# A change to a kernel

A Trainium2 kernel in Tile for eight cores. Each change is traced through the code before it is run; then its result is given, and at the end why.

## The inputs

From the reference program:

~~~python
D_MODEL = 1024
BATCH = 1
SEQ = 512
DEPTH = 1
GRID_W = 64
CTX_LEN = 256
N_ADA = 6
HG_HEADS = 8
HG_DK = 128
HG_DV = 128
HG_CHUNK = 64
CONV_CH = 1024
CONV_K = 31
ATT_HEADS = 8
ATT_KV_HEADS = 4
ATT_GROUP = ATT_HEADS // ATT_KV_HEADS
HEAD_DIM = 128
ROPE_THETA = 10000.0
Q_BLOCK = 128
PEER_HEADS = 8
PEER_NKEYS = 128
PEER_EXPERTS = PEER_NKEYS * PEER_NKEYS
PEER_DQ = 256
PEER_TOPK = 16
PEER_BLOCK = 128
N_BRANCH = 3
EPS = 1e-6
ALPHA = (2 * DEPTH) ** 0.25
BETA = (8 * DEPTH) ** -0.25
IN_SPLITS = (
    ('hg_q', HG_HEADS * HG_DK),
    ('hg_f_fwd', HG_HEADS * HG_DK),
    ('hg_f_bwd', HG_HEADS * HG_DK),
    ('hg_i', HG_HEADS * HG_DV),
    ('hg_g', HG_HEADS * HG_DV),
    ('conv_glu', 2 * CONV_CH),
    ('att_q', ATT_HEADS * HEAD_DIM),
    ('att_k', ATT_KV_HEADS * HEAD_DIM),
    ('att_v', ATT_KV_HEADS * HEAD_DIM),
    ('merge_gate', N_BRANCH * D_MODEL),
)
IN_WIDTH = sum(w for _, w in IN_SPLITS)
_first_inputs = setup_float32
~~~

The reference program's inputs, by name, type and shape, before any split over the cores:

~~~text
x: bfloat16 [1, 512, 1024]
c: bfloat16 [1, 1024]
ctx: bfloat16 [1, 256, 1024]
c_ctx: bfloat16 [1024]
w_ada: bfloat16 [1, 1024, 6144]
b_ada: bfloat16 [1, 6144]
w_in: bfloat16 [1, 1024, 12288]
hg_lb_logits: bfloat16 [1, 2, 1024]
hg_norm_g: bfloat16 [1, 128]
w_hg_o: bfloat16 [1, 1024, 1024]
conv_dw: bfloat16 [1, 31, 1024]
conv_b: bfloat16 [1, 1024]
conv_ln_g: bfloat16 [1, 1024]
conv_ln_b: bfloat16 [1, 1024]
w_conv_o: bfloat16 [1, 1024, 1024]
att_qn_g: bfloat16 [1, 128]
att_kn_g: bfloat16 [1, 128]
w_att_o: bfloat16 [1, 1024, 1024]
w_out: bfloat16 [1, 1024, 1024]
ln1_g: bfloat16 [1, 1024]
ln1_b: bfloat16 [1, 1024]
peer_wq: bfloat16 [1, 1024, 2048]
peer_k1: bfloat16 [1, 128, 128]
peer_k2: bfloat16 [1, 128, 128]
peer_u: bfloat16 [1, 16384, 1024]
peer_v: bfloat16 [1, 16384, 1024]
ln2_g: bfloat16 [1, 1024]
ln2_b: bfloat16 [1, 1024]
~~~

## The kernel

This version passes the check below. Parts that the changes do not touch are left out, as marked.

~~~python
import numpy as np
import ml_dtypes
from concourse import mybir
import concourse.bass as bass
from concourse.masks import make_identity
from concourse.kernels.custom_comms.mesh import tile_mesh_allgather_device, tile_mesh_alltoall_device
BF = mybir.dt.bfloat16
F32 = mybir.dt.float32
U32 = mybir.dt.uint32
A = mybir.AluOpType
AF = mybir.ActivationFunctionType
AX = mybir.AxisListType
EX = ("core_a", "core_b", "hbm")
GROUPS = [list(range(8))]
EPS = 1e-6
ALPHA = 2.0 ** 0.25
TINY = float(np.finfo(np.float32).tiny)
def input_shard_spec():
    return {"peer_u": (None, EX, None), "peer_v": (None, EX, None)}
def _bf(a):
    return np.ascontiguousarray(a).astype(ml_dtypes.bfloat16)
def _level_masks():
    s = np.arange(128)[:, None]
    t = np.arange(128)[None, :]
    out = [(s == t)]
    for lv in range(7):
        n = 1 << lv
        out.append((s // (2 * n) == t // (2 * n)) & (s // n != t // n))
    return _bf(np.stack(out, 1).astype(np.float32))
def _rope_tables():
    t = np.arange(512)
    inv = 10000.0 ** (-np.arange(32, dtype=np.float64) / 32)
    ang = np.concatenate([(t // 64)[:, None] * inv, (t % 64)[:, None] * inv], -1)
    cos = np.repeat(np.cos(ang), 2, axis=-1)
    sin = np.repeat(np.sin(ang), 2, axis=-1)
    sin[:, 0::2] *= -1
    f = lambda a: np.ascontiguousarray(a.reshape(4, 128, 128).transpose(1, 0, 2)).astype(np.float32)
    return f(cos), f(sin)
def _select_rows():
    p, c, m = np.ogrid[:128, :4, :64]
    return _bf(((p % 16 == m // 4) & (m % 4 == c)).astype(np.float32))
def _quarter_mean():
    p = np.arange(64)
    return ((p[:, None] // 4 == p[None, :] // 4) * 0.25).astype(np.float32)
def _iota_tokens():
    return _bf(np.broadcast_to(np.arange(128, dtype=np.float32)[None, :, None], (128, 128, 8)))
def kernel(tc, ins, outs):
    nc = tc.nc
    V, S, P, T, Q = nc.vector, nc.scalar, nc.gpsimd, nc.tensor, nc.sync
    from contextlib import ExitStack
    est = ExitStack()
    cp = est.enter_context(tc.sbuf_pool(name="consts", bufs=1))
    big = est.enter_context(tc.sbuf_pool(name="big", bufs=1))
    ps = est.enter_context(tc.psum_pool(name="ps", bufs=1))
    def bt(kb, shape, dt, name, bufs=1):
        return big.tile(shape, dt, name=name, tag=name, offset=int(kb * 1024), bufs=bufs)
    def pt(tag, shape, dt=F32, bufs=1):
        return ps.tile(shape, dt, name=tag, tag=tag, bufs=bufs)
    def ag(out, src, stream=None):
        tile_mesh_allgather_device(tc, out, src, "R p f -> S p R f", replica_groups=GROUPS, stream=stream)
    ring = [0]
    def mm_tile():
        ring[0] += 1
        return one_tile() if ring[0] % 3 else fill_tile()
    def one_tile():
        return pt("mm", [128, 512], F32, 2)
    def fill_tile(dt=F32):
        return ps.tile([128, 1024 if dt == BF else 512], dt, name="fill", tag="fill", bufs=1)
    def tr_tile(dt=BF):
        return ps.tile([128, 1024 if dt == BF else 512], dt, name="tr", tag="tr", bufs=2)
    def after(a, b):
        tc.add_manual_dep(a.ins, b.ins.name, mybir.DependencyInfo(mybir.DependencyClass.Sync, mybir.DependencyReason.DATA))
    def sc_tile():
        return pt("sc", [128, 512], F32, 2)
    pid = Q.partition_id()
    rr = Q.snap(pid)
    kv = Q.snap(pid // 2)
    r0 = Q.snap(pid * 128)
    t0 = Q.snap(pid * 64)
    c0 = Q.snap(pid // 2 * 256)
    k0 = Q.snap(pid % 2 * 4)
    idb = cp.tile([128, 128], BF, name="idb")
    idf = cp.tile([128, 128], F32, name="idf")
    make_identity(nc, idf[:])
    V.tensor_copy(idb[:], idf[:])
    mhalf = cp.tile([128, 64], F32, name="mhalf")
    V.memset(mhalf[:], -0.5)
    onesb = cp.tile([128, 128], BF, name="onesb")
    V.memset(onesb[:], 1.0)
    wj = [cp.tile([128, 8, 128], BF, name=f"wj{j}") for j in range(3)]
    adaB = cp.tile([128, 8, 4], F32, name="adaB")
    cols1 = cp.tile([128, 16], F32, name="cols1")
    cols2 = cp.tile([128, 35], F32, name="cols2")
    k1T = cp.tile([128, 128], BF, name="k1T")
    k2T = cp.tile([128, 128], BF, name="k2T")
    selr = cp.tile([128, 4, 64], BF, name="selr")
    qmean = cp.tile([64, 64], F32, name="qmean")
    epsc = cp.tile([128, 1], F32, name="epsc")
    V.memset(epsc[:], EPS)
    iot16 = cp.tile([128, 16], BF, name="iot16")
    xl = cp.tile([64, 1024], BF, name="xl")
    thg = [cp.tile([128, 512], BF, name=f"thg{j}") for j in range(3)]
    p1 = tc.sbuf_pool(name="p1", bufs=1)
    w1 = p1.__enter__()
    rowsc = w1.tile([16, 128], BF, name="rowsc")
    rows1 = w1.tile([16, 128], BF, name="rows1")
    rows2 = w1.tile([35, 128], BF, name="rows2")
    def rows_bcast(dst, cols, n, m=128):
        for j in range(n):
            T.transpose(dst[0:m, j * 128:(j + 1) * 128], cols[:, j:j + 1].to_broadcast([128, m]), idf[:])
    def rsqrt(dst, src, n, parts=128):
        P.tensor_tensor(dst, src, mhalf[0:parts, 0:n], A.pow)
    xn = bt(0, [128, 6, 1024], BF, "xn")
    dg = bt(32, [128, 31, 128], BF, "dg")
    xT = bt(44, [128, 8, 768], BF, "xT")
    wtok = bt(56, [128, 8, 4, 128], BF, "wtok")
    wsec = {n: bt(64 + 2 * i, [128, 8, 128], BF, "w_" + n) for i, n in enumerate(("ff", "fb", "q", "g", "ca", "cg"))}
    for n, kb in (("m0", 40), ("m1", 42)):
        wsec[n] = bt(kb, [128, 8, 128], BF, "w_" + n)
    wsec["m2"] = bt(24, [128, 8, 128], BF, "w_m2")
    wa = bt(82, [128, 6, 8, 128], BF, "wa")
    sl = lambda ap: ap.rearrange("(k p) -> k p", p=128)
    S.dma_start(out=rowsc[0:8, :], in_=sl(ins["c"][0]))
    S.dma_start(out=rowsc[8:16, :], in_=sl(ins["c_ctx"][:]))
    wada = ins["w_ada"][0].rearrange("(k p) (j n) -> p j k n", p=128, n=1024)
    def load_ada(j):
        return Q.dma_start(out=wa[:, j, :, :], in_=wada[:, j, :, bass.ds(r0, 128)])
    cr = ins["ctx"][0].rearrange("(a p) d -> p a d", p=128)
    xr = ins["x"][0].rearrange("(a p) d -> p a d", p=128)
    S.dma_start(out=xn[:, 0:2, 0:512], in_=cr[:, :, 0:512])
    adaR = bt(140, [128, 8, 16], F32, "adaR")
    ada1 = bt(140.5, [128, 16], F32, "ada1")
    abias = bt(140.75, [128, 2, 2, 2, 2], F32, "abias")
    rowsb = bt(141, [10, 128], BF, "rowsb")
    colsb = bt(141.5, [128, 10], F32, "colsb")
    wa01 = wa[:, 0:2].rearrange("p j k n -> p j (k n)").rearrange("p j (k n) -> p j k n", n=256)
    for j in range(2):
        Q.dma_start(out=wa01[:, j], in_=wada[:, j, bass.ds(k0, 4), bass.ds(c0, 256)])
    bada = ins["b_ada"][0].rearrange("(j n) -> j n", n=1024)
    for j in range(2):
        Q.dma_start(out=rowsb[6 + 2 * j:8 + 2 * j, :], in_=bada[j, bass.ds(c0, 256)].rearrange("(b n) -> b n", b=2))
    Q.dma_start(out=rowsb[0:6, :], in_=bada[:, bass.ds(r0, 128)])
    S.dma_start(out=rows1[0:8, :], in_=sl(ins["ln1_g"][0]))
    S.dma_start(out=rows1[8:16, :], in_=sl(ins["ln1_b"][0]))
    S.dma_start(out=xn[:, 2:6, 0:512], in_=xr[:, :, 0:512])
    Q.dma_start(out=rows2[0:31, :], in_=ins["conv_dw"][0][:, bass.ds(r0, 128)])
    Q.dma_start(out=rows2[31:32, :], in_=ins["conv_b"][:, bass.ds(r0, 128)])
    Q.dma_start(out=rows2[32:33, :], in_=ins["conv_ln_g"][:, bass.ds(r0, 128)])
    Q.dma_start(out=rows2[33:34, :], in_=ins["conv_ln_b"][:, bass.ds(r0, 128)])
    S.dma_start(out=rows2[34:35, :], in_=ins["hg_norm_g"][0:1, :])
    ET = mybir.EngineType
    man = tc.manual_schedule(engines={ET.PE, ET.DVE, ET.Activation})
    man.__enter__()
    tp = tr_tile()
    T.transpose(tp[:, 0:16], rowsc[:], idb[0:16, 0:16])
    colsc = w1.tile([128, 16], F32, name="colsc")
    V.tensor_copy(colsc[:], tp[:, 0:16])
    csig = w1.tile([128, 16], F32, name="csig")
    S.activation(csig[:], colsc[:], AF.Sigmoid)
    cT = w1.tile([128, 8, 2], BF, name="cT")
    for i in range(2):
        V.tensor_tensor(cT[:, :, i], csig[:, 8 * i:8 * i + 8], colsc[:, 8 * i:8 * i + 8], A.mult)
    tp = tr_tile()
    T.transpose(tp[:, 0:10], rowsb[:], idb[0:10, 0:10])
    V.tensor_copy(colsb[:], tp[:, 0:10])
    for b in range(2):
        for j in range(2):
            V.tensor_scalar(abias[:, b, :, j, :], colsb[:, 6 + 2 * j + b:7 + 2 * j + b].unsqueeze(2).to_broadcast([128, 2, 2]), float(j), 0.5, A.add, A.mult)
    bcol = w1.tile([128, 6], F32, name="bcol")
    V.tensor_copy(bcol[:, 2:6], colsb[:, 2:6])
    V.tensor_scalar(bcol[:, 4:5], bcol[:, 4:5], 1.0, None, A.add)
    pa = mm_tile()
    pav = pa[:, 0:16].rearrange("p (b h j c) -> p b h j c", b=2, h=2, j=2)
    cTh = cT[:].rearrange("p (h k) c -> p h k c", h=2)
    for j in range(2):
        for b in range(2):
            for k in range(4):
                T.matmul(pav[:, b, :, j, :], wa01[:, j, k, 128 * b:128 * b + 128], cTh[:, :, k, :], start=k == 0, stop=k == 3)
    ada1_done = V.tensor_tensor(ada1[:], pa[:, 0:16], abias[:].rearrange("p b h j c -> p (b h j c)"), A.add)
    tile_mesh_allgather_device(tc, adaR[:], ada1[:], "R p f -> S p R f", replica_groups=GROUPS)
    adaA = w1.tile([128, 8, 4], F32, name="adaA")
    adv = adaR[:].rearrange("p (s h) (b g f) -> p s h b g f", h=2, b=2, g=2)
    V.tensor_tensor(adaA[:].rearrange("p (s b) f -> p s b f", b=2), adv[:, :, 0, :, 0, :], adv[:, :, 1, :, 1, :], A.add)
    tp = tr_tile()
    T.transpose(tp[:, 0:16], rows1[:], idb[0:16, 0:16])
    V.tensor_copy(cols1[:], tp[:, 0:16])
    def hold(**kw):
        after(Q.dma_start(**kw), ada1_done)
    hold(out=xn[:, 0:2, 512:1024], in_=cr[:, :, 512:1024])
    hold(out=xn[:, 2:6, 512:1024], in_=xr[:, :, 512:1024])
    win = ins["w_in"][0].rearrange("(k p) (c n) -> p k c n", p=128, n=128)
    def load_in(dst, blk):
        after(Q.dma_start(out=dst, in_=win[:, :, bass.ds(blk, 1), :].rearrange("p k c n -> p k (c n)")), ada1_done)
    load_in(wsec["ff"][:], rr + 8)
    load_in(wsec["fb"][:], rr + 16)
    load_in(wsec["q"][:], rr)
    load_in(wtok[:, :, 0, :], rr + 24)
    load_in(wtok[:, :, 1, :], kv + 68)
    load_in(wtok[:, :, 2, :], kv + 64)
    load_in(wtok[:, :, 3, :], rr + 56)
    masks = bt(117, [128, 8, 128], BF, "masks")
    hold(out=masks[:], in_=nc.inline_tensor(_level_masks(), name="lvmask")[:])
    cosT = bt(128, [128, 4, 128], F32, "cosT")
    sinT = bt(130, [128, 4, 128], F32, "sinT")
    c_np, s_np = _rope_tables()
    gq = w1.tile([128, 128], BF, name="gq")
    gk = w1.tile([128, 128], BF, name="gk")
    hold(out=cosT[:], in_=nc.inline_tensor(c_np, name="ropec")[:])
    hold(out=sinT[:], in_=nc.inline_tensor(s_np, name="ropes")[:])
    hold(out=gq[:], in_=ins["att_qn_g"][0:1, :].to_broadcast([128, 128]))
    hold(out=gk[:], in_=ins["att_kn_g"][0:1, :].to_broadcast([128, 128]))
    load_in(wsec["cg"][:], rr + 48)
    load_in(wsec["ca"][:], rr + 40)
    for j in range(2, 6):
        after(load_ada(j), ada1_done)
    load_in(wsec["g"][:], rr + 32)
    kn = w1.tile([128, 2, 128], BF, name="kn")
    hold(out=kn[:, 0, :], in_=ins["peer_k1"][0])
    hold(out=kn[:, 1, :], in_=ins["peer_k2"][0])
    for j in range(3):
        load_in(wsec[f"m{j}"][:], rr + (72 + 8 * j))
    for j, n in enumerate(("w_hg_o", "w_conv_o", "w_att_o")):
        hold(out=wj[j][:], in_=ins[n][0].rearrange("(k p) n -> p k n", p=128)[:, :, bass.ds(r0, 128)])
    hold(out=xl[:], in_=ins["x"][0][bass.ds(t0, 64), :])
    hold(out=selr[:], in_=nc.inline_tensor(_select_rows(), name="selrows")[:])
    hold(out=qmean[:], in_=nc.inline_tensor(_quarter_mean(), name="qmeanm")[:])
    hold(out=iot16[:], in_=nc.inline_tensor(_bf(np.tile(np.arange(16, dtype=np.float32), (128, 1))), name="iota16")[:])
    wout = bt(96, [128, 8, 1024], BF, "wout")
    wor = ins["w_out"][0].rearrange("(k p) n -> p k n", p=128)
    def wout_load():
        for i in range(2):
            hold(out=wout[:, 4 * i:4 * i + 4, :], in_=wor[:, 4 * i:4 * i + 4, :])
    wqr = ins["peer_wq"][0].rearrange("(k p) n -> p k n", p=128)
    wqk = {}
    def wq_load(*ks, gate=None):
        for k in ks:
            wqk[k] = bt(64 + 4 * k, [128, 2048], BF, f"wqk{k}")
            after(Q.dma_start(out=wqk[k][:], in_=wqr[:, k, :]), gate or ada1_done)
    wq_load(3)
    xparts = ((1, slice(0, 256)), (0, slice(256, 768)))
    coef = lambda k, c: (adaA[:, k, 2 + c:3 + c], adaA[:, k, c:c + 1])
    def mod(eng, dst, src, k, c):
        sc_, sh_ = coef(k, c)
        if eng is S:
            S.activation(dst, src, AF.Identity, bias=sh_, scale=sc_)
        else:
            eng.tensor_scalar(dst, src, sc_, sh_, A.mult, A.add)
    xtp = {}
    def x_tr(k):
        xtp[k] = tr_tile() if k % 4 < 2 else ps.tile([128, 1024], BF, name="mm", tag="mm", bufs=2)
        for a in range(6):
            T.transpose(xtp[k][:, a * 128:(a + 1) * 128], xn[:, a, k * 128:(k + 1) * 128], idb[:])
    for k in range(8):
        x_tr(k)
        for c, sl_ in xparts[::-1]:
            mod(S if k % 2 else V, xT[:, k, sl_], xtp[k][:, sl_], k, c)
    tp = tr_tile()
    T.transpose(tp[:, 0:35], rows2[:], idb[0:35, 0:35])
    V.tensor_copy(cols2[:], tp[:, 0:35])
    V.tensor_scalar(cols2[:, 32:35], cols2[:, 32:35], 0.5, None, A.mult)
    cdw = w1.tile([128, 31], F32, name="cdw")
    V.tensor_scalar(cdw[:], cols2[:, 0:31], 0.5, None, A.mult)
    dgi = [0]
    def dgs(n):
        for i in range(dgi[0], min(31, dgi[0] + n)):
            V.tensor_scalar(dg[:, i, :], idb[:], cdw[:, i:i + 1], None, A.mult)
        dgi[0] = min(31, dgi[0] + n)
    def dgs_act(n):
        for i in range(dgi[0], min(31, dgi[0] + n)):
            S.activation(dg[:, i, :], idb[:], AF.Copy, scale=cdw[:, i:i + 1])
        dgi[0] = min(31, dgi[0] + n)
    def feat(w, o, ks, ctx=False):
        lo, n = (0, 256) if ctx else (256, 512)
        for k in ks:
            T.matmul(o[:, 0:n], w[:, k, :], xT[:, k, lo:lo + n], start=k == 0, stop=k == 7)
    FF = [bt(120 + 3 * i, [128, 768], F32, n) for i, n in enumerate(("Ff", "Fb"))]
    KK = [w1.tile([128, 768], BF, name=n) for n in ("Kf", "Kb")]
    TT = {}
    def tprod(lv, d):
        src = TT[lv - 1, d] if lv else FF[d][:, 256:768]
        if lv >= 8:
            return
        v2 = src.rearrange("p (n two) -> p n two", two=2)
        t2 = w1.tile([128, 512 >> (lv + 1)], F32, name=f"T{d}_{lv}")
        V.tensor_tensor(t2[:], v2[:, :, 0], v2[:, :, 1], A.mult)
        TT[lv, d] = t2[:]
    def forget_post(d, o, ctx):
        lo, m = (0, 256) if ctx else (256, 512)
        S.activation(KK[d][:, lo:lo + m], o[:, 0:m], AF.Sigmoid, scale=-1.0)
        S.activation(FF[d][:, lo:lo + m], o[:, 0:m], AF.Sigmoid)
        V.tensor_scalar(FF[d][:, lo:lo + m], FF[d][:, lo:lo + m], TINY, None, A.max)
    all8 = range(8)
    o1 = mm_tile()
    feat(wsec["ff"], o1, all8)
    dgs(12)
    forget_post(0, o1, False)
    o2 = mm_tile()
    feat(wsec["fb"], o2, all8)
    tprod(0, 0)
    dgs(6)
    forget_post(1, o2, False)
    o3 = mm_tile()
    feat(wsec["q"], o3, all8)
    kd = w1.tile([128, 512], BF, name="kd", tag="b512", bufs=3)
    V.tensor_tensor(kd[:], KK[0][:, 256:768], KK[1][:, 256:768], A.add)
    tprod(0, 1)
    qsg = w1.tile([128, 512], F32, name="qsg", tag="f512", bufs=3)
    qs = w1.tile([128, 512], BF, name="qs")
    S.activation(qsg[:], o3[:], AF.Sigmoid)
    o4 = mm_tile()
    feat(wsec["ff"], o4, all8, True)
    V.tensor_tensor(qs[:], qsg[:], o3[:], A.mult)
    Qd = [bt(126 + i, [128, 512], BF, n) for i, n in enumerate(("Qf", "Qb"))]
    for d in range(2):
        V.tensor_tensor(Qd[d][:], qs[:], FF[d][:, 256:768], A.mult)
    forget_post(0, o4, True)
    o5 = mm_tile()
    feat(wsec["fb"], o5, all8, True)
    forget_post(1, o5, True)
    wq_load(0)
    vv = w1.tile([128, 6, 256], BF, name="vv")
    vi, va = vv[:, :, 0:128], vv[:, :, 128:256]
    QK = bt(0, [128, 10, 128], F32, "QK")
    r1 = bt(5, [128, 8, 128], F32, "r1")
    r2 = bt(9, [128, 8, 128], F32, "r2")
    QR = bt(13, [128, 10, 128], BF, "QR")
    CG = bt(16, [128, 8, 128], F32, "CG")
    SG = bt(20, [128, 8, 128], F32, "SG")
    ss = w1.tile([128, 20], F32, name="ss")
    junk = w1.tile([128, 128], BF, name="junk")
    fills, posts = [], []
    def add_fill(pe, post=None):
        fills.append((pe, post))
    def run_fill(n):
        for _ in range(n):
            if fills:
                pe, post = fills.pop(0)
                pe()
                if post:
                    posts.append(post)
    def run_posts():
        todo = posts[:]
        posts.clear()
        for p_ in todo:
            p_()
    def tok_item(a):
        box = {}
        n = 384 if a < 2 else 512
        def half(ks):
            if 0 in ks:
                box["o"] = mm_tile()
            for k in ks:
                T.matmul(box["o"][:, 0:n], xT[:, k, a * 128:(a + 1) * 128], wtok[:, k, 0:n // 128, :].rearrange("p c n -> p (c n)"), start=k == 0, stop=k == 7)
        def post():
            o = box["o"]
            if a < 2:
                V.tensor_copy(QK[:, 8 + a, :], o[:, 256:384])
            else:
                V.tensor_copy(QK[:, 0:8, :].rearrange("p (c a) n -> p c a n", c=2)[:, ::-1, a - 2, :], o[:, 256:512].rearrange("p (c n) -> p c n", c=2))
            S.copy(vv[:, a, :], o[:, 0:256])
            for i in (8 + a,) if a < 2 else (a + 2, a - 2):
                S.activation(junk[:], QK[:, i, :], AF.Square, accum_out=ss[:, i:i + 1])
        add_fill(lambda: half(range(4)))
        add_fill(lambda: half(range(4, 8)), post)
    def feat_item(name, post):
        box = {}
        def half(ks):
            if 0 in ks:
                box["o"] = one_tile() if name == "g" else mm_tile()
            feat(wsec[name], box["o"], ks)
        add_fill(lambda: half(range(4)))
        add_fill(lambda: half(range(4, 8)), lambda: post(box["o"]))
    ch = lambda t, c: t[:, c * 128:(c + 1) * 128]
    cth = w1.tile([128, 512], F32, name="cth", tag="f512", bufs=3)
    ub = w1.tile([128, 542], BF, name="ub")
    V.memset(ub[:], 0.0)
    gth = w1.tile([128, 512], BF, name="gth", tag="b512", bufs=3)
    sg = w1.tile([128, 512], F32, name="sg", tag="f512", bufs=3)
    uc = w1.tile([128, 512], BF, name="uc")
    ucs = w1.tile([128, 512], BF, name="ucs", tag="b512", bufs=3)
    gk2 = w1.tile([128, 128], F32, name="gk2")
    ada2 = w1.tile([128, 4], F32, name="ada2")
    def g_post(o):
        S.activation(gth[:], o[:], AF.Tanh, scale=0.5)
        V.scalar_tensor_tensor(sg[:], gth[:], 1.0, o[:], A.add, A.mult)
    def cg_post(o):
        S.activation(cth[:], o[:], AF.Tanh, scale=0.5)
    def ca_post(o):
        V.scalar_tensor_tensor(ub[:, 15:527], cth[:], 1.0, o[:], A.add, A.mult)
    cbox = {}
    def taps(i0, i1):
        if i0 == 0:
            cbox["o"] = fill_tile()
        for i in range(i0, i1):
            T.matmul(cbox["o"][:], dg[:, i, :], ub[:, i:i + 512], start=i == 0, stop=i == 30)
    def taps_post():
        S.activation(uc[:], cbox["o"][:], AF.Identity, bias=cols2[:, 31:32])
        S.activation(ucs[:], cbox["o"][:], AF.Square, bias=cols2[:, 31:32])
    abox = {}
    def ada_pe():
        pb = tr_tile(F32)
        abox["o"] = pb
        for j in range(2, 6):
            for k in range(8):
                T.matmul(pb[:, 2 * j:2 * j + 2], wa[:, j, k, :], cT[:, k, :], start=k == 0, stop=k == 7)
    def ada_post():
        V.tensor_tensor(ada2[:], abox["o"][:, 4:12].rearrange("p (j s) -> p j s", s=2)[:, :, 0], bcol[:, 2:6], A.add)
        tile_mesh_allgather_device(tc, adaB[:], ada2[:], "R p f -> S p R f", replica_groups=GROUPS)
    kbox = {}
    def kn_pe():
        kbox["o"] = tr_tile()
        for i in range(2):
            T.transpose(kbox["o"][:, i * 128:(i + 1) * 128], kn[:, i, :], idb[:])
    def kn_post():
        V.tensor_copy(k1T[:], kbox["o"][:, 0:128])
        V.tensor_copy(k2T[:], kbox["o"][:, 128:256])
# ... lines 417 to 425 left out
    one1 = w1.tile([128, 256], F32, name="one1")
    V.memset(one1[:], 1.0)
    EE = [w1.tile([128, 256], F32, name=n) for n in ("Ef", "Eb")]
# ... lines 429 to 432 left out
    def ctx_scan(d):
        if d == 0:
            V.tensor_tensor_scan(rv(EE[0][:, 0:255]), rv(FF[0][:, 1:256]), one1[:, 0:255], 1.0, A.mult, A.mult)
        else:
            V.tensor_tensor_scan(EE[1][:, 1:256], FF[1][:, 0:255], one1[:, 0:255], 1.0, A.mult, A.mult)
        V.tensor_tensor(KK[d][:, 0:256], KK[d][:, 0:256], EE[d][:], A.mult)
    kts = []
    def ctx_tr():
        for d in range(2):
            tp = tr_tile()
            for a in range(2):
                T.transpose(tp[:, a * 128:(a + 1) * 128], KK[d][:, a * 128:(a + 1) * 128], idb[:])
            kt = w1.tile([128, 2, 128], BF, name=f"kt{d}")
            S.copy(kt[:], tp[:, 0:256].rearrange("p (a n) -> p a n", a=2))
            kts.append(kt)
    def ctx_state(ds):
        for d in ds:
            o = tr_tile(F32)
            for a in range(2):
                T.matmul(o[:, 0:128], kts[d][:, a, :], vi[:, a, :], start=a == 0, stop=a == 1)
            st = w1.tile([128, 128], BF, name=f"st{d}")
            S.copy(st[:], o[:, 0:128])
            S0.append(st)
    def rope_tables_g(a):
        if a == 0:
            P.tensor_scalar(gk2[:], gk[:], float(np.sqrt(128.0)), None, A.mult)
        for i, g in enumerate((gq, gk2)):
            op = P.tensor_tensor(CG[:, 4 * i + a, :], cosT[:, a, :], g[:], A.mult)
            if i == 0 and marks:
                after(op, marks[-1])
            P.tensor_tensor(SG[:, 4 * i + a, :].rearrange("p (n two) -> p n two", two=2), sinT[:, a, :].rearrange("p (n two) -> p n two", two=2), sw(g[:]), A.mult)
    def rope_a(i):
        if i == 0:
            V.tensor_scalar(ss[:, 0:10], ss[:, 0:10], 128 * EPS, None, A.add)
            rsqrt(ss[:, 10:20], ss[:, 0:10], 10)
        V.tensor_tensor(r1[:, 4 * i:4 * i + 4, :], QK[:, 4 * i:4 * i + 4, :], CG[:, 4 * i:4 * i + 4, :], A.mult)
    def rope_b(i):
        hs = slice(4 * i, 4 * i + 4)
        V.tensor_tensor(prt(r2[:, hs, :]), prt(QK[:, hs, :])[:, :, ::-1], prt(SG[:, hs, :]), A.mult)
    def rope_c():
        V.tensor_tensor(QR[:, 0:4, :], r1[:, 0:4, :], r2[:, 0:4, :], A.add)
        V.tensor_tensor(r1[:, 4:8, :], r1[:, 4:8, :], r2[:, 4:8, :], A.add)
        for a in range(2):
            V.scalar_tensor_tensor(QR[:, 8 + a, :], QK[:, 8 + a, :], ss[:, 18 + a:19 + a], gk2[:], A.mult, A.mult)
        for a in range(4, 8):
            S.activation(QR[:, a, :], r1[:, a, :], AF.Copy, scale=ss[:, 10 + a:11 + a])
    def many(*fs):
        for f in fs:
            f()
    nm = w1.tile([128, 4, 8], F32, name="nm")
    pT = w1.tile([128, 6, 512], BF, name="pT")
    at_box = {}
    def att_scores(a):
        oa, ob = (sc_tile(), sc_tile()) if a == 2 else (one_tile(), one_tile())
        T.matmul(oa[:, 0:512], qkT[:, a, :], qkT[:, 4:8, :].rearrange("p a n -> p (a n)"), start=True, stop=True)
        T.matmul(ob[:, 0:256], qkT[:, a, :], qkT[:, 8:10, :].rearrange("p a n -> p (a n)"), start=True, stop=True)
        at_box[a] = (oa, ob)
    def att_max(a):
        oa, ob = at_box[a]
        V.tensor_reduce(nm[:, a, 0:1], oa[:, 0:512], axis=AX.X, op=A.max)
        V.tensor_reduce(nm[:, a, 1:2], ob[:, 0:256], axis=AX.X, op=A.max)
        V.tensor_scalar(nm[:, a, 2:3], nm[:, a, 0:1], nm[:, a, 1:2], -1.0, A.max, A.mult)
        V.tensor_scalar(nm[:, a, 2:3], nm[:, a, 2:3], ss[:, 10 + a:11 + a], None, A.mult)
    def att_exp(a):
        oa, ob = at_box[a]
        pe = w1.tile([128, 768], BF, name="pe", tag="pe", bufs=2)
        sc_ = ss[:, 10 + a:11 + a]
        S.activation(pe[:, 0:512], oa[:, 0:512], AF.Exp, bias=nm[:, a, 2:3], scale=sc_, accum_out=nm[:, a, 3:4])
        S.activation(pe[:, 512:768], ob[:, 0:256], AF.Exp, bias=nm[:, a, 2:3], scale=sc_, accum_out=nm[:, a, 4:5])
        at_box[a] = pe
    def att_norm(a):
        pe = at_box[a]
        V.tensor_tensor(nm[:, a, 5:6], nm[:, a, 3:4], nm[:, a, 4:5], A.add)
        V.reciprocal(nm[:, a, 6:7], nm[:, a, 5:6])
        V.tensor_scalar(pe[:], pe[:], nm[:, a, 6:7], None, A.mult)
    def att_tr(a):
        tp = tr_tile()
        for b in range(6):
            T.transpose(tp[:, b * 128:(b + 1) * 128], at_box[a][:, b * 128:(b + 1) * 128], idb[:])
        S.copy(pT[:, :, a * 128:(a + 1) * 128], tp[:, 0:768].rearrange("p (b n) -> p b n", b=6))
    mbox = {}
    def m_pe(j):
        mbox[j] = sc_tile() if j == 2 else pt("acc", [128, 512])
        feat(wsec[f"m{j}"], mbox[j], all8)
    def m_post(j):
        S.activation(thg[j][:], mbox[j][:], AF.Tanh, scale=0.5)
    qkT = w1.tile([128, 10, 128], BF, name="qkT")
    def qk_tr():
        for i in range(2):
            tp = tr_tile()
            for a in range(5):
                T.transpose(tp[:, a * 128:(a + 1) * 128], QR[:, 5 * i + a, :], idb[:])
            S.copy(qkT[:, 5 * i:5 * i + 5, :], tp[:, 0:640].rearrange("p (a n) -> p a n", a=5))
    un = {}
    ur = ins["peer_u"][0].rearrange("(a p) d -> p a d", p=128)
    def u_load(i, gate=None):
        un[i] = bt((136, 140, 56, 60, 32, 36, 48, 52)[i], [128, 2, 1024], BF, f"un{i}")
        after(Q.dma_start(out=un[i][:], in_=ur[:, 2 * i:2 * i + 2, :]), gate or ada1_done)
    warm = w1.tile([128, 1], F32, name="warm")
# ... lines 532 to 539 left out
    middle = {4: lambda: ctx_state([1]), 5: lambda: kn_pe(), 7: lambda: att_scores(0)}
    S.activation(warm[:], epsc[:], AF.Exp)
    nfill = {-1: 2, 0: 2, 1: 2, 2: 4, 3: 4, 4: 2, 5: 2, 6: 2, 7: 2, 8: 2}
    run_fill(2)
# ... lines 544 to 546 left out
    first = [True]
    def pv(dst, v, p_):
        T.matmul(dst, v, p_, start=first[0], stop=False, skip_group_check=True)
        first[0] = False
    def pm_tile():
        return w1.tile([128, 4, 128], BF, name="pm", tag="pm", bufs=5)
# ... lines 553 to 634 left out
    sq = w1.tile([128, 512], BF, name="sq", tag="b512", bufs=3)
    hg1 = w1.tile([128, 512], F32, name="hg1", tag="f512", bufs=3)
    rs = w1.tile([128, 8], F32, name="rs")
    st1 = w1.tile([128, 8], F32, name="st1")
    stA = w1.tile([128, 8, 8], F32, name="stA")
    hg2 = w1.tile([128, 512], BF, name="hg2")
    mv = w1.tile([128, 24], F32, name="mv")
    cn = w1.tile([128, 512], F32, name="cn", tag="f512", bufs=3)
    cnt = w1.tile([128, 512], F32, name="cnt", tag="f512", bufs=3)
    cv2 = w1.tile([128, 512], BF, name="cv2")
    at2 = w1.tile([128, 512], BF, name="at2")
# ... lines 646 to 716 left out
    def u_tr(n, act=False, late=None):
        for i in range(uidx[0], uidx[0] + n):
            if late is not None:
                tp = ps.tile([128, 1024], BF, name="sc", tag="sc", bufs=2)
            else:
                ring[0] += 1
                tp = fill_tile(BF) if ring[0] % 3 == 0 else ps.tile([128, 1024], BF, name="mm", tag="mm", bufs=2)
# ... lines 724 to 736 left out
    vsb = bt(32, [128, 16, 1024], BF, "vsb")
    vr = ins["peer_v"][0].rearrange("(a p) d -> p a d", p=128)
    g1row = w2.tile([64, 1024], F32, name="g1row")
    g2b = w2.tile([128, 1024], F32, name="g2b")
    Gp = w2.tile([128, 8], F32, name="Gp")
    Bp = w2.tile([128, 8], F32, name="Bp")
# ... lines 743 to 747 left out
    mixb = w2.tile([128, 512], BF, name="mixb")
    def proj(n, j, act):
        o = mm_tile()
        for k in range(8):
            T.matmul(o[:], wj[j][:, k, :], act[:, k, :], start=k == 0, stop=k == 7)
        if n == 0:
            V.scalar_tensor_tensor(mix[:], thg[j][:], 1.0, o[:], A.add, A.mult)
        else:
            V.scalar_tensor_tensor(mt[:], thg[j][:], 1.0, o[:], A.add, A.mult)
            V.tensor_tensor(mixb[:] if n == 2 else mix[:], mix[:], mt[:], A.add)
    def grow(g, c, m, scale):
        for i in range(2):
            o = sc_tile()
            rows_bcast(o, adaB[:, 4 * i:4 * i + 4, c], 4, m)
            S.activation(g[:, 512 * i:512 * i + 512], o[0:m, :], AF.Copy, scale=scale)
    g2c = w2.tile([128, 8], BF, name="g2c")
# ... lines 764 to 770 left out
    mixA = w2.tile([128, 8, 64], BF, name="mixA")
# ... lines 772 to 775 left out
    bst = w2.tile([64, 2, 6], F32, name="bst")
# ... lines 777 to 790 left out
    def gated(**kw):
        after(Q.dma_start(**kw), z0)
    lnr = {}
    for n in ("ln1_g", "ln1_b"):
        lnr[n] = w2.tile([64, 1024], BF, name=n + "r")
        gated(out=lnr[n][:], in_=ins[n][0:1, :].to_broadcast([64, 1024]))
    for n in ("ln2_g", "ln2_b"):
        lnr[n] = w2.tile([64, 256], BF, name=n + "r")
        gated(out=lnr[n][:], in_=ins[n][0].rearrange("(c n) -> c n", c=4).unsqueeze(0).to_broadcast([16, 4, 256]))
    iod = w2.tile([128, 128, 8], BF, name="iod")
    gated(out=iod[:], in_=nc.inline_tensor(_iota_tokens(), name="iotatok")[:])
    bag = w2.tile([64, 4], F32, name="bag")
# ... lines 803 to 814 left out
    nb = w2.tile([64, 1024], BF, name="nb")
    hl = w2.tile([128, 8, 64], BF, name="hl")
    ht = w2.tile([128, 4, 64], F32, name="ht")
# ... lines 818 to 834 left out
    qT = w2.tile([128, 16, 64], BF, name="qT")
# ... lines 836 to 844 left out
        after(Q.dma_start(out=vsb[:, 2 * i:2 * i + 2, :], in_=vr[:, 2 * i:2 * i + 2, :]), first_q)
    x1 = bt(124, [64, 1024], F32, "x1")
    res = bt(136, [64, 4, 256], F32, "res")
    rh = bt(140, [64, 2, 4, 256], BF, "rh")
    after(P.tensor_tensor(x1[:], nb[:], lnr["ln1_g"][:], A.mult), cpq)
    P.tensor_tensor(x1[:], x1[:], lnr["ln1_b"][:], A.add)
    P.tensor_scalar(x1[:], x1[:], ALPHA, None, A.mult)
    for j in range(4):
        Q.dma_start(out=res[:, j, :], in_=x1[16 * j:16 * j + 16, :].rearrange("q (c n) -> q c n", c=4))
    nqmean = w2.tile([64, 64], F32, name="nqmean")
# ... lines 855 to 857 left out
    SS = []
# ... lines 859 to 866 left out
    W = bt(96, [128, 16, 512], BF, "W")
    wperm = lambda ap: ap.rearrange("p (j s q) -> p s j q", j=4, s=8)
    def u_step(e):
        o = mm_tile()
        for k in range(8):
            T.matmul(o[:], uT[:, e, k, :], hA[:, :, k, :], start=k == 0, stop=k == 7)
        return S.activation(wperm(W[:, e, :]), o[:].rearrange("p (s j q) -> p s j q", s=8, j=4), AF.Gelu_apprx_tanh)
    v8 = [w2.tile([128, 4, 16], F32, name=f"v8_{i}") for i in range(2)]
    ix = [w2.tile([128, 4, 16], U32, name=f"ix{i}") for i in range(2)]
    for i in range(2):
        for h in range(4):
            tm = w2.tile([128, 128], F32, name="tm", tag="tm", bufs=2)
# ... lines 879 to 883 left out
    ixb = w2.tile([128, 2, 4, 16], BF, name="ixb")
    for i in range(2):
        P.tensor_copy(ixb[:, i], ix[i][:])
    cand = w2.tile([128, 4, 112], F32, name="cand")
    V.tensor_tensor(cand[:, :, 0:64].rearrange("p h (a b) -> p h a b", b=16), v8[0][:, :, 0:4].unsqueeze(3).to_broadcast([128, 4, 4, 16]), v8[1][:].unsqueeze(2).to_broadcast([128, 4, 4, 16]), A.add)
    V.tensor_tensor(cand[:, :, 64:112].rearrange("p h (a b) -> p h a b", b=4), v8[0][:, :, 4:16].unsqueeze(3).to_broadcast([128, 4, 12, 4]), v8[1][:, :, 0:4].unsqueeze(2).to_broadcast([128, 4, 12, 4]), A.add)
    c16 = w2.tile([128, 4, 16], F32, name="c16")
    pos = w2.tile([128, 4, 16], U32, name="pos")
    for h in range(4):
        tm = w2.tile([128, 112], F32, name="tm", tag="tm", bufs=2)
# ... lines 894 to 898 left out
    d16 = w2.tile([128, 4, 16], F32, name="d16")
    V.tensor_tensor(d16[:], c16[:], c16[:, :, 0:1].to_broadcast([128, 4, 16]), A.subtract)
    pk = w2.tile([128, 3, 64], BF, name="pk")
    pkv = lambda i: pk[:, i, :].rearrange("p (h j) -> p h j", h=4)
    tq = w2.tile([128, 4, 64], U32, name="tq")
# ... lines 904 to 908 left out
    ab = w2.tile([128, 2, 64], BF, name="ab")
# ... lines 910 to 912 left out
    for i in range(2):
        eq = w2.tile([128, 4, 16, 16], BF, name="eq", tag="eq", bufs=2)
# ... lines 915 to 918 left out
    for e in range(10):
        u_step(e)
        if e == 5:
            S.activation(d16[:], d16[:], AF.Exp)
            Z = w2.tile([128, 8], F32, name="Z")
# ... lines 924 to 926 left out
    pkT = w2.tile([128, 3, 64], BF, name="pkT")
# ... lines 928 to 935 left out
    def g_step(g):
        j = g // 2
        bcp = lambda i: pkT[:, i, 8 * g:8 * g + 8].unsqueeze(1).to_broadcast([128, 128, 8])
        oh1 = w2.tile([128, 128, 8], BF, name="oh1", tag="oh1", bufs=2)
        oh2 = w2.tile([128, 128, 8], BF, name="oh2", tag="oh2", bufs=2)
# ... lines 941 to 956 left out
    def wmul(j, hs=(0, 1)):
        for h in hs:
            es = slice(8 * h, 8 * h + 8)
            wv = W[:, es, 128 * j:128 * j + 128].rearrange("p e (s q) -> p e s q", s=8)
            r = V.tensor_tensor(wv, wv, Gr[j][:, :, es, :].rearrange("p s e q -> p e s q"), A.mult)
        return r
    def v_half(j, i, mid=None):
        hs = slice(512 * i, 512 * i + 512)
        o = mm_tile()
        for e in range(16):
            T.matmul(o[:], W[:, e, 128 * j:128 * j + 128], vsb[:, e, hs], start=e == 0, stop=e == 15)
            if e == 7 and mid:
                mid()
        V.tensor_tensor(part[j][:, hs], o[:], g2b[:, hs], A.mult)
    fo = {}
    def f_pre(j):
        fo[j] = sc_tile()
        for i in range(2):
            T.matmul(fo[j][0:64, 0:256], idb[0:64, 0:64], rh[:, i, j, :], start=i == 0, stop=False)
    bgs = {}
    def f_stats(j, src):
        bs = w2.tile([64, 6], F32, name=f"bs{j}")
        bg = w2.tile([64, 8], F32, name=f"bg{j}")
        bgs[j] = bg
        V.bn_stats(bs[:], src)
        V.bn_aggr(bg[:, 0:2], bs[:])
        V.scalar_tensor_tensor(bg[:, 1:2], bg[:, 0:1], bg[:, 0:1], bg[:, 1:2], A.mult, A.add)
    def f_sel(j):
        o = fo[j]
        for c in range(4):
            T.matmul(o[0:64, 0:256], selr[:, c, :], parA[j][:, 256 * c:256 * c + 256], start=False, stop=c == 3)
        f_stats(j, o[0:64, 0:256])
    sr = [bt(64 + 4 * j, [64, 8, 256], BF, f"sr{j}") for j in range(2)]
    def f_gather(j):
        for r in range(8):
            Q.dma_start(out=sr[j][:, r, :], in_=parA[j][16 * r:16 * r + 16, :].rearrange("q (c n) -> q c n", c=4))
    def f_reduce(j):
        o = w2.tile([64, 256], F32, name="frd", tag="frd", bufs=2)
        fo[j] = o
        V.tensor_reduce(o[:], sr[j][:].rearrange("p r n -> p n r"), axis=AX.X, op=A.add)
        V.tensor_tensor(o[:], o[:], res[:, j, :], A.add)
        f_stats(j, o[:])
    def f_norm(j):
# ... lines 1000 to 1003 left out
        fn = w2.tile([64, 256], F32, name="fn", tag="fn", bufs=2)
        fin = w2.tile([64, 256], BF, name="fin", tag="fin", bufs=2)
# ... lines 1006 to 1017 left out
    def f_out(j):
        tile_mesh_allgather_device(tc, fA[j][:], bgs[j][:], "R p f -> S p R f", replica_groups=GROUPS)
        Q.dma_start(out=outv[:, j, :, :], in_=fA[j][:])
# ... lines 1021 to 1067 left out
~~~

## The check

Each version is built for the chip and then run in the instruction-level simulator with its race detector on. The run must end, and the outputs must be finite and agree with the reference within bounds. A version can fail by a data race, a semaphore race, a deadlock, NaN or inf, wrong values, a read of memory that it has not written, or a refusal by the build. The simulator fills memory that was never written with NaN and refuses most reads of bytes that still belong to an earlier tile. Tile gives a tile its slot at its first write; tiles of one tag take their slots in the order in which the code first writes them, while other ready work may be reordered; a deadlock over slots is found when the kernel is built. The race detector takes semaphore waits and drains, with what follows from them, as order. Queue order serves between TensorE's matmuls and transposes, except in the row-tile case below; on another engine it does not order a compute instruction's write after an earlier compute instruction's read, whatever the distance. It also counts as data races, when nothing orders them, two engines on one PSUM bank and 32-partition quadrant, reads included; two matmuls from different row tiles of one tiling mode into one bank and quadrant; and two Pool instructions in which different Q7 cores both read or both write the same 16 partitions, the cores being counted from each operand's start partition. A wait on an engine's compute instruction covers its earlier compute instructions. Most reads of SBUF or PSUM bytes last written under another tensor's name are refused, padding included.

## Change 1, to the kernel above

~~~diff
--- before.py
+++ after.py
@@ -134,29 +134,29 @@
     rowsb = bt(141, [10, 128], BF, "rowsb")
     colsb = bt(141.5, [128, 10], F32, "colsb")
     wa01 = wa[:, 0:2].rearrange("p j k n -> p j (k n)").rearrange("p j (k n) -> p j k n", n=256)
+    bada = ins["b_ada"][0].rearrange("(j n) -> j n", n=1024)
     for j in range(2):
         Q.dma_start(out=wa01[:, j], in_=wada[:, j, bass.ds(k0, 4), bass.ds(c0, 256)])
-    bada = ins["b_ada"][0].rearrange("(j n) -> j n", n=1024)
-    for j in range(2):
         Q.dma_start(out=rowsb[6 + 2 * j:8 + 2 * j, :], in_=bada[j, bass.ds(c0, 256)].rearrange("(b n) -> b n", b=2))
     Q.dma_start(out=rowsb[0:6, :], in_=bada[:, bass.ds(r0, 128)])
-    S.dma_start(out=rows1[0:8, :], in_=sl(ins["ln1_g"][0]))
-    S.dma_start(out=rows1[8:16, :], in_=sl(ins["ln1_b"][0]))
-    S.dma_start(out=xn[:, 2:6, 0:512], in_=xr[:, :, 0:512])
     Q.dma_start(out=rows2[0:31, :], in_=ins["conv_dw"][0][:, bass.ds(r0, 128)])
     Q.dma_start(out=rows2[31:32, :], in_=ins["conv_b"][:, bass.ds(r0, 128)])
     Q.dma_start(out=rows2[32:33, :], in_=ins["conv_ln_g"][:, bass.ds(r0, 128)])
     Q.dma_start(out=rows2[33:34, :], in_=ins["conv_ln_b"][:, bass.ds(r0, 128)])
-    S.dma_start(out=rows2[34:35, :], in_=ins["hg_norm_g"][0:1, :])
     ET = mybir.EngineType
     man = tc.manual_schedule(engines={ET.PE, ET.DVE, ET.Activation})
     man.__enter__()
+    csig = w1.tile([128, 16], F32, name="csig")
+    S.activation(csig[:, 0:1], epsc[:], AF.Sigmoid)
     tp = tr_tile()
     T.transpose(tp[:, 0:16], rowsc[:], idb[0:16, 0:16])
     colsc = w1.tile([128, 16], F32, name="colsc")
     V.tensor_copy(colsc[:], tp[:, 0:16])
-    csig = w1.tile([128, 16], F32, name="csig")
     S.activation(csig[:], colsc[:], AF.Sigmoid)
+    S.dma_start(out=rows1[0:8, :], in_=sl(ins["ln1_g"][0]))
+    S.dma_start(out=rows1[8:16, :], in_=sl(ins["ln1_b"][0]))
+    S.dma_start(out=xn[:, 2:6, 0:512], in_=xr[:, :, 0:512])
+    S.dma_start(out=rows2[34:35, :], in_=ins["hg_norm_g"][0:1, :])
     cT = w1.tile([128, 8, 2], BF, name="cT")
     for i in range(2):
         V.tensor_tensor(cT[:, :, i], csig[:, 8 * i:8 * i + 8], colsc[:, 8 * i:8 * i + 8], A.mult)
~~~

### Trace

1. Hunk by hunk.
- `bada` (a DRAM view) is defined earlier; the two loops over `j` merge, so Q issues `wa01[:, 0]`, `rowsb[6:8]`, `wa01[:, 1]`, `rowsb[8:10]`.
- Four ACT-queue DMAs leave the load block: `rows1[0:8]`, `rows1[8:16]`, `xn[:, 2:6, 0:512]`, `rows2[34:35]`.
- `csig` is created earlier, and a new `S.activation(csig[:, 0:1], epsc[:], AF.Sigmoid)` is the first ACT operation under `man`.
- The four DMAs reappear after the full `csig` activation, inside the manual schedule.
No PSUM tile, tag or shape changes.

2. Merged loop. `bada` has shape [6, 1024] and nothing rebinds it between the old and new places. For j=0, `rowsb[6 + 2 * j:8 + 2 * j, :]` is rows 6–7; for j=1 it is rows 8–9. The later DMA writes rows 0–5. All ten rows are written before `T.transpose(tp[:, 0:10], rowsb[:], ...)`. The bytes and the source slices are unchanged, and the destinations are disjoint. Only the issue order on Q moves.

3. New activation, operands. Input `epsc` is [128, 1] F32, filled by `V.memset(epsc[:], EPS)` in the constants, so its bytes are written under that name before the read. Output `csig[:, 0:1]` is [128, 1] F32 in SBUF at offset 0 of the row. Both start at partition 0. ScalarE accepts this, and the kernel later reads the same tile in `S.activation(warm[:], epsc[:], AF.Exp)`. The VectorE-to-ScalarE dependency is a tracked RAW edge, so a semaphore wait is generated. The memset itself waits for nothing ACT does.

4. Does the dummy value survive? `S.activation(csig[:], colsc[:], AF.Sigmoid)` writes all 16 columns, column 0 included, and comes next among ACT's activations. The only readers are the two `V.tensor_tensor(cT...)` lines, written after it. With i=0 the slice is 0:8, with i=1 it is 8:16; both read the second write. Could the two writes to column 0 land the wrong way round? Both are on ScalarE, whose queue the Trainium skill calls strict FIFO, and access history records the overlap as a WAW dependency between two instructions, so order is demanded there too. No reader lies between them, hence no write after an earlier read. Finite sigmoid(1e-6) is about 0.5 in any case.

5. Moved DMAs against their readers.
- `rows1`: first reader is `T.transpose(tp[:, 0:16], rows1[:], idb[0:16, 0:16])`, after `adaA`, later in the text than the new place. Rows 0–7 and 8–15 are both written.
- `rows2[34:35]`: first reader is `T.transpose(tp[:, 0:35], rows2[:], ...)` after the `x_tr` loop; rows 0–30, 31, 32, 33 still come from Q and 34 from ACT, 35 in all.
- `xn[:, 2:6, 0:512]`: first reader is `x_tr(0)`, with a=2..5, far below. The other half comes through `hold`, on columns 512:1024, disjoint.
Every reader therefore sees the DMA as an earlier writer and gets its completion wait.

6. Does fixing ACT's order produce a cycle? ACT now runs: `rowsc` DMAs, `xn[:, 0:2]` DMA, dummy, full `csig`, four DMAs. The full `csig` needs `colsc`, which needs the PE transpose, which needs `rowsc` (two DMAs issued earlier on ACT) and `idb`. None needs `rows1`, `rows2` or `xn`. The chain onwards, `cT`, `pa`, `ada1_done`, needs `wa01`, `rowsb`, `csig`, and Q supplies the first two. The held Q loads wait on `ada1_done`, which waits on nothing that the moved DMAs deliver. PE reaches the `rows1` transpose after the `pa` matmuls, and by then ACT has only the finished `csig` in front of those DMAs. No cycle.

7. Slots. `csig`, `rows1` and `rows2` are single-buffer `w1` tiles with their own names; only the order of first writes changes (`csig` before `rows1`), with the same sizes. `xn` sits at fixed 0–12 KiB and was first written by the context load, which has not moved. `QK` (0–5 KiB) and `r1` reuse those bytes only after `x_tr`, so release still follows the moved write and its readers.

8. Semaphores. A DMA issued on ACT counts only when the full 16 arrives; moving the issue point changes which generated wait precedes it, and no hand-written wait existed in these lines. No `after` edge names a moved instruction, so no explicit wait was lost.

9. Weighing. The riskiest new access is the dummy write to `csig[:, 0:1]`; it is closed by the full `S.activation(csig[:], ...)` that precedes every reader. The second risk is ACT-issued DMAs inside the manual order, closed by the dependency chain in step 6. No fault was found, so the forecast is a pass.

Verdict before the run: it passes the check (chance of passing: 92 in 100).

### Result

The version passed the check.

## Why change 1 passed

A near version read memory that it had not written, or went out of bounds:

~~~text
concourse.bass_interp.WorkerFailure: Worker process crashed during simulation: 1 (exit code 1), 2 (exit code 1), 3 (exit code 1), 4 (exit code 1), 5 (exit code 1), 6 (exit code 1), 7 (exit code 1), 8 (exit code 1)
Worker 1 raised ValueError: rowsb_159: access pattern [[256, 2], [1, 256]] at element offset 768, with 2-byte elements, spans bytes [0, 512) of each partition, counted from the tensor's first byte there, but the tensor's bytes there are [0, 256). On trn2 a run past the end does not wrap into the next partition: it lands on whatever is allocated after the tensor in the same one. Keep the access inside the tensor, or allocate one tensor that covers the whole range
[cut]
~~~

From that version to this one:

~~~diff
--- before.py
+++ after.py
@@ -138,6 +138,5 @@
     for j in range(2):
         Q.dma_start(out=wa01[:, j], in_=wada[:, j, bass.ds(k0, 4), bass.ds(c0, 256)])
-        if j == 0:
-            Q.dma_start(out=rowsb[6:10, :].rearrange("(j b) n -> j b n", b=2), in_=bada[0:2, bass.ds(c0, 256)].rearrange("j (b n) -> j b n", b=2))
+        Q.dma_start(out=rowsb[6 + 2 * j:8 + 2 * j, :], in_=bada[j, bass.ds(c0, 256)].rearrange("(b n) -> b n", b=2))
     Q.dma_start(out=rowsb[0:6, :], in_=bada[:, bass.ds(r0, 128)])
     Q.dma_start(out=rows2[0:31, :], in_=ins["conv_dw"][0][:, bass.ds(r0, 128)])
~~~

The place that could most easily have broken is the merged loop that loads the bias rows of `rowsb`, a [10, 128] BF tile with 256 bytes in each partition. This version keeps one DMA for each `j`, into `rowsb[6 + 2 * j:8 + 2 * j, :]`: rows 6–7, then rows 8–9, with the partition as dim 0 and 128 elements along each row.

The near version replaced the pair by one DMA into `rowsb[6:10, :].rearrange("(j b) n -> j b n", b=2)`. There `b` steps whole partitions behind `j`. The message prints `[[256, 2], [1, 256]]` at element offset 768, which is row 6 (6 × 128): two positions two rows apart, each with a run of 256 elements, 512 bytes where the tensor has 256. The message gives the rule, that a run past the end stays in the same partition, and the Trainium skill says that a DMA on SBUF takes its partition from dim 0 alone.

The rest holds by printed order. The full `S.activation(csig[:], colsc[:], AF.Sigmoid)` overwrites the dummy value before either `cT` line reads it. The moved DMAs precede the transposes of `rows1`, `rows2` and `xn`, and `ada1_done` needs none of them, so no cycle forms.

The trace in hindsight. The forecast was right. Step 2 decided it: it ran `j` = 0 and 1, found rows 6–7 and 8–9, and saw that slices and bytes stay as they were. It did not name the partition rule that the near version breaks, though its row numbers satisfy it. Steps 4 to 6 closed the dummy write, the moved DMAs and the order on ACT. The pass settles, for this run, the doubts about a cycle and about the two `csig` writes. Only the words "the only readers" in step 4 reach into left-out lines; those lines all come later in the text, so a reader there would still follow the full write. Behaviour on the chip: not run.

To carry over. When small DMAs into SBUF rows are regrouped, check that each destination pattern reaches partitions through dim 0 only; a split such as "(j b) n -> j b n" on the partition axis puts a whole-partition step in a later dim.
